# A change to a kernel

A Trainium2 kernel in raw Bass. Each change is traced through the code before it is run; then its result is given, and at the end why.

## The inputs

From the reference program:

~~~python
D_MODEL = 1024
BATCH = 1
SEQ = 1024
DEPTH = 1
CHUNK = 64
Q_BLOCK = 128
PLE_DIM = 256
DEEPNORM_ALPHA = (2 * DEPTH) ** 0.25
DEEPNORM_BETA = (8 * DEPTH) ** -0.25
LN_EPS = 1e-5
RMS_EPS = 1e-6
MIX_WIDTH = D_MODEL
HEAD_DIM = 64
POOL_WIDTH = MIX_WIDTH // 4
POOL_GROUPS = 4
POOL_GROUP_DIM = POOL_WIDTH // POOL_GROUPS
POOL_WINDOWS = (2, 4, 8, 16)
SSD_WIDTH = 3 * MIX_WIDTH // 8
SSD_HEADS = SSD_WIDTH // HEAD_DIM
SSD_GROUPS = 2
SSD_STATE = 128
SSD_CONV = 4
SSD_XBC_WIDTH = SSD_WIDTH + 2 * SSD_GROUPS * SSD_STATE
SB_WIDTH = MIX_WIDTH - POOL_WIDTH - SSD_WIDTH
SB_HEADS = SB_WIDTH // HEAD_DIM
COL_POOL = 0
COL_Z = COL_POOL + POOL_WIDTH
COL_XBC = COL_Z + SSD_WIDTH
COL_DT = COL_XBC + SSD_XBC_WIDTH
COL_Q = COL_DT + SSD_HEADS
COL_K = COL_Q + SB_WIDTH
COL_V = COL_K + SB_WIDTH
IN_COLS = COL_V + SB_WIDTH
D_FF = ((8 * D_MODEL // 3 + 255) // 256) * 256
FFN_CONV = 3
kernel_name = 'hybrid_pool_ssd_stickbreak_deepnorm_trunk'
_drawn_inputs = setup_inputs
def setup_inputs(seed: int = 0) -> dict:
    key = jax.random.key(seed)
    ks = jax.random.split(key, 26)
    def nrm(k, shape, scale):
        return jax.random.normal(k, shape, jnp.float32) * scale
    dt0 = jnp.exp(jax.random.uniform(ks[6], (DEPTH, SSD_HEADS), jnp.float32, np.log(1e-3), np.log(1e-1)))
    return {
        'x': nrm(ks[0], (BATCH, SEQ, D_MODEL), 1.0),
        'p': nrm(ks[1], (DEPTH, BATCH, SEQ, PLE_DIM), 1.0),
        'w_in': nrm(ks[2], (DEPTH, D_MODEL, IN_COLS), D_MODEL ** -0.5),
        'pool_w': nrm(ks[3], (DEPTH, POOL_GROUPS, POOL_GROUP_DIM, POOL_GROUP_DIM), POOL_GROUP_DIM ** -0.5),
        'pool_scale': 1.0 + nrm(ks[4], (DEPTH, POOL_WIDTH), 0.1),
        'ssd_conv_w': nrm(ks[5], (DEPTH, SSD_CONV, SSD_XBC_WIDTH), SSD_CONV ** -0.5),
        'ssd_conv_b': nrm(ks[7], (DEPTH, SSD_XBC_WIDTH), 0.01),
        'ssd_dt_bias': dt0 + jnp.log(-jnp.expm1(-dt0)),
        'ssd_a_log': jnp.log(jax.random.uniform(ks[8], (DEPTH, SSD_HEADS), jnp.float32, 1.0, 16.0)),
        'ssd_d': 1.0 + nrm(ks[9], (DEPTH, SSD_HEADS), 0.1),
        'ssd_norm_w': 1.0 + nrm(ks[10], (DEPTH, SSD_WIDTH), 0.05),
        'w_out': nrm(ks[11], (DEPTH, MIX_WIDTH, D_MODEL), MIX_WIDTH ** -0.5 * DEEPNORM_BETA),
        'ln1_g': 1.0 + nrm(ks[12], (DEPTH, D_MODEL), 0.05),
        'ln1_b': nrm(ks[13], (DEPTH, D_MODEL), 0.01),
        'ffn_w_up': nrm(ks[14], (DEPTH, D_MODEL, 2 * D_FF), D_MODEL ** -0.5),
        'ffn_conv_w': nrm(ks[15], (DEPTH, FFN_CONV, 2 * D_FF), FFN_CONV ** -0.5),
        'ffn_conv_b': nrm(ks[16], (DEPTH, 2 * D_FF), 0.01),
        'ffn_w_down': nrm(ks[17], (DEPTH, D_FF, D_MODEL), D_FF ** -0.5 * DEEPNORM_BETA),
        'ln2_g': 1.0 + nrm(ks[18], (DEPTH, D_MODEL), 0.05),
        'ln2_b': nrm(ks[19], (DEPTH, D_MODEL), 0.01),
        'ple_w_gate': nrm(ks[20], (DEPTH, D_MODEL, D_MODEL), D_MODEL ** -0.5),
        'ple_w_proj': nrm(ks[21], (DEPTH, PLE_DIM, D_MODEL), PLE_DIM ** -0.5 * DEEPNORM_BETA),
    }
def setup_inputs(seed=0):
    import zlib
    import numpy as np
    out = dict(_drawn_inputs(seed))
    spreads = {}
    factors = {'pool_scale': 2.836,
     'ssd_conv_b': 8.0,
     'ssd_d': 2.94,
     'ssd_norm_w': 3.986,
     'ln1_b': 5.434,
     'ffn_conv_b': 8.0,
     'ln2_b': 5.693}
    for name, (base, spread) in spreads.items():
        noise = np.random.default_rng([zlib.crc32(name.encode()), seed]).standard_normal(out[name].shape)
        drawn = base * np.exp(spread * noise) if base else spread * noise
        out[name] = __import__('jax').numpy.asarray(drawn.astype(out[name].dtype))
    for name, factor in factors.items():
        out[name] = (out[name] * factor).astype(out[name].dtype)
    return out
~~~

## The kernel

This version passes the check below. Parts that the changes do not touch are left out, as marked.

~~~python
from contextlib import ExitStack
import numpy as np
import concourse.bass as bass
from concourse import mybir
F32 = mybir.dt.float32
F32R = mybir.dt.float32r
I32 = mybir.dt.int32
SIGN = -2 ** 31
ALU = mybir.AluOpType
ACT = mybir.ActivationFunctionType
P = 128
D = 1024
S = 1024
HALF = 512
KT = D // P
MT = S // P
HEAD = 64
POOL_W = 256
SSD_W = 384
SSD_HEADS = 6
STATE = 128
CONV = 4
FF = 2816
FF_TILES = FF // P
PER_CHUNK = 2
CHUNKS = FF_TILES // PER_CHUNK
FF_CONV = 3
PLE_TILES = 2
ALPHA = 2.0 ** 0.25
LN_EPS = 1e-5
RMS_EPS = 1e-6
SCALE = HEAD ** -0.5
PAIRS = 3
BIG = 3.0e38
NEG = -3.0e4
COL_Z = POOL_W
COL_XBC = COL_Z + SSD_W
COL_DT = COL_XBC + SSD_W + 4 * STATE
COL_Q = COL_DT + SSD_HEADS
COL_K = COL_Q + 384
COL_V = COL_K + 384
H_TILES = ["x0", "x1", "x2", "B0", "B1", "C0", "C1", "z0", "z1", "z2", "p0", "p1"]
WINDOWS = [["v1", "q1", "k1", "x0", "x1", "x2"], ["v2", "q2", "k2", "B0", "B1", "C0"],
           ["dt", "C1", "z0", "z1", "z2", "p0", "p1"]]
IN_TILES = ["v0", "q0", "k0"] + [t for w in WINDOWS for t in w]
IN_COLS = {"q": COL_Q, "k": COL_K, "v": COL_V, "x": COL_XBC, "B": COL_XBC + SSD_W,
           "C": COL_XBC + SSD_W + 2 * STATE, "z": COL_Z, "p": 0}
TURNED = ["v0", "v1", "v2", "dt"]
UNITS = [("in", 0), ("in", 1)] + [("x", i) for i in range(KT)] + [("in", i) for i in range(2, len(IN_TILES))]
OUT_ORDER = [5, 6, 7, 0, 1, 3, 2, 4]
# ... lines 51 to 57 left out
UNIT = {u: n for n, u in enumerate(UNITS)}
RAWS = 2
RINGS = 3
RING_OF = {}
# ... lines 62 to 65 left out
TABLES = ["ident", "ones", "tri_le", "mask_lt", "cap_lt", "cap_le", "neg_ge", "neg_lt",
          "pool_cnt", "rms_0", "rms_1", "rms_2", "from_first", "from_last"]
STEPS = [(g, qh, kb, hd) for g in range(PAIRS) for qh in range(2)
         for kb in range(4 * qh + 3, -1, -1) for hd in range(2)]
NSTEP = len(STEPS)
PER_PAIR = NSTEP // PAIRS
def first_col(n):
    _, qh, kb, _ = STEPS[n]
    return max(0, P * kb - HALF * qh)
def on_diagonal(n):
    _, qh, kb, _ = STEPS[n]
    return kb >= 4 * qh
def ple_item(kind, j):
    return (2 * j if j > 1 else j) + (0 if kind == "gate" else 1 if j > 1 else 2)
def raw_place(n):
    return n if n < UNIT[("x", 0)] else n - KT
# ... lines 82 to 110 left out
PROLOGUE, BY_STEP = projection_plan()
PLACE = {}
for _it in PROLOGUE + [x[0] for s in BY_STEP for x in s]:
    PLACE[(_it[1], _it[2]) if _it[0] != "turn" else ("turn%d" % _it[1], _it[2])] = _it[3]
DONE_AT = [[it for it, part, parts in s if part == parts - 1] for s in BY_STEP]
STARTS = {}
for _s, _ps in enumerate(BY_STEP):
    for _it, _part, _parts in _ps:
        if _it[0] == "tile" and _it[2] == 0 and _part == 0:
            STARTS[IN_TILES.index(_it[1])] = _s
SPLIT_AT = {}
for _r in range(5, len(IN_TILES)):
    SPLIT_AT.setdefault(STARTS[_r - 2] + 1, []).append(_r)
CONV_AT = [26, 31, 36, 50, 54, 58, 63]
DT_AT = 57
SUMS_AT = 2 + next(s for s, d in enumerate(DONE_AT) if any(it[0] == "sums" for it in d))
BY_RING = {r: n for n, r in RING_OF.items()}
QK_ORDER = [(it[1], it[2]) for it in PROLOGUE + [i for d in DONE_AT for i in d]
            if it[0] == "tile" and it[1][0] in "qk"]
TASKS = ["xt0", "xt1", "xt2", "xt3", "bt0", "bt1", "st0", "st1", "st2", "st3", "cb0", "cb1", "cu0", "cu1",
         "cu2", "cu3", "yy0", "cu4", "cu5", "yy1", "po0", "po1", "yy2", "rm0", "sp0", "sp2"]
TAIL = TASKS.index("rm0")
def task_place(name):
    pairs = [t % 4 if t < TAIL else 2 + (t - TAIL) % 2 for t in range(len(TASKS))]
    t = TASKS.index(name)
    return pairs[t], pairs[:t].count(pairs[t])
DTN = MT * SSD_HEADS
PARAM_SIZES = {"conv_w": 28, "conv_b": 7, "pool_scale": 2, "pool_inv": 2, "ssd_d": 3, "norm_w": 3, "dt_bias": DTN,
               "a_log": DTN, "ln1_g": KT, "ln1_b": KT, "ff_w": 3 * 2 * FF_TILES, "ff_b": 2 * FF_TILES}
PARAMS, N_PARAMS = {}, 0
for _k, _n in PARAM_SIZES.items():
    PARAMS[_k] = N_PARAMS
    N_PARAMS += _n
def build(nc, ctx, a, out):
    kb = 1024
    top = [2 * kb]
    def put(name, shape, dt=F32, at=None):
        size = -(-4 * int(np.prod(shape[1:])) // 32) * 32
        if at is None:
            at = top[0]
            top[0] += size
        assert at + size <= 229368, (name, at, size)
        return nc.alloc_sbuf_tensor_at(name, shape, dt, offset=at)
    def sem(name):
        return ctx.enter_context(nc.semaphore(name))
# ... lines 156 to 167 left out
    xl = put("x_lo", [P, KT, S], F32R)
    mh = put("mix_hi", [P, KT, S], F32R, x0)
    ml = put("mix_lo", [P, KT, S], F32R, x0 + 32 * kb)
    xdt = put("x_dt", [P, MT, SSD_W], F32, x0 + 2 * 4 * kb)
# ... lines 172 to 175 left out
    def over(name, shape, first, dt=F32, of=0):
        assert first + (4 * int(np.prod(shape[1:])) + of * kb) / (4 * kb) <= 28, name
        return put(name, shape, dt, slot0 + (4 * first + of) * kb)
# ... lines 179 to 186 left out
    vt = over("v_t", [P, S], 12)
    zs = over("z_scaled", [P, 3, HALF], 18)
    sph = over("sp_hi", [P, 3, HALF], 18, F32R, 6)
    spl = over("sp_lo", [P, 3, HALF], 18, F32R, 12)
    na = over("neg_abs", [P, 2, HALF], 18, F32, 18)
    u = over("weights", [P, 2, HALF], 18, F32, 22)
    sp = over("softplus", [P, HALF], 18, F32, 26)
    sb = over("sb_out", [P, PAIRS, S], 25)
    cv = over("conv", [P, 7, S], 0)
    bn = over("b_natural", [P, 2, MT, P], 13)
    hs = over("states", [P, MT, SSD_W], 15)
    cb = over("cb", [P, 2, S], 18)
    wt = [over("decayed%d" % i, [P, 2, S], (20, 25)[i]) for i in range(2)]
# ... lines 200 to 222 left out
    ps = ctx.enter_context(nc.psum_tensor("ps", [P, 8, HALF], F32))
    def two(i):
        return ps[:, 2 * i:2 * i + 2, :].rearrange("p b n -> p (b n)")
    def table(name):
        return tab[:, TABLES.index(name), :]
    def param(name, i=0, n=1):
        c = PARAMS[name] + i
        return par[:, c:c + n]
# ... lines 231 to 235 left out
    split_done = sem("split_done")
# ... lines 237 to 245 left out
    pool_chain = sem("pool_chain")
# ... lines 247 to 249 left out
    d_full = sem("d_full")
    d_free = [sem("d_free%d" % i) for i in range(4)]
# ... lines 252 to 254 left out
    xw_done = sem("xw_done")
    hg_done, sq_done, nrm_done = sem("hg_done"), sem("sq_done"), sem("nrm_done")
    var_done, sqrt_done = sem("var_done"), sem("sqrt_done")
    rms_done = sem("rms_done")
    mixh = sem("mix_hi_done")
# ... lines 260 to 262 left out
    x_in, y_full, y_read, v_eps, v_sqrt = sem("x_in"), sem("y_full"), sem("y_read"), sem("v_eps"), sem("v_sqrt")
# ... lines 264 to 272 left out
    def meet(eng, k):
        eng.drain().then_inc(barrier, 1)
        eng.wait_ge(barrier, 4 * k)
    def wait_evacuated(eng, p):
        eng.wait_ge(p_free[p % 2], p // 2 + 1)
    def bank_of(p):
        return ps[:, p if p < 4 else p % 2, :]
    def unit_place(n, lo):
        kind, i = UNITS[n]
        if kind == "x":
            return (xl if lo else xh)[:, i, :]
        if kind == "out":
            return (ol if lo else oh)[i][:, :]
        if kind == "p":
            return (pl if lo else ph)[:, i, :]
        if kind == "proj":
            return (pwl if lo else pwh)[:, i, :]
        return (wl if lo else wh)[:, RING_OF[n] % RINGS, :]
    def wait_ring_free(eng, n, it=0):
        if n not in RING_OF or RING_OF[n] < RINGS:
            return
        kind, i = UNITS[BY_RING[RING_OF[n] - RINGS]]
        if kind == "in":
            eng.wait_ge(p_full, PLACE[(IN_TILES[i], 1)] + 1)
        elif kind == "gate":
            eng.wait_ge(u_full, ple_item("gate", i) + 1)
        elif kind == "up":
            eng.wait_ge(u_full, 2 * KT + i + 1 + 4 * it)
        else:
            eng.wait_ge(dn_full, 16 * (i // 2 + 1) + 16 * it)
    def unit_raw(n):
        return stage[:, UNITS[n][1], :] if UNITS[n][0] == "x" else raw[:, n % RAWS, :]
    def hi(n, it=0):
        if UNITS[n][0] == "x":
            nc.scalar.wait_ge(x_raw[UNITS[n][1]], 16)
        else:
            nc.scalar.wait_ge(raw_in[n % RAWS], 16 * (raw_place(n) // RAWS + 1) + 16 * 6 // RAWS * it)
        wait_ring_free(nc.scalar, n, it)
        nc.scalar.activation(unit_place(n, False), unit_raw(n), ACT.Copy).then_inc(hi_done, 1)
    def lo(n, it=0, eng=nc.vector):
        eng.wait_ge(hi_done, n + 1 + 6 * it)
        eng.tensor_tensor(unit_place(n, True), unit_raw(n), unit_place(n, False).bitcast(F32),
                                ALU.subtract).then_inc(split_done, 1)
    def per_head(row, c):
        return sm[:, row, c * SSD_HEADS:(c + 1) * SSD_HEADS].unsqueeze(2).broadcast_to([P, SSD_HEADS, HEAD])
    def heads(ap):
        return ap.rearrange("p (h d) -> p h d", h=SSD_HEADS)
    block = ctx.enter_context(nc.Block())
    @block.sync
    def _(eng):
        def unit_source(n):
            kind, i = UNITS[n]
            return a["u_" + kind][i]
        def load(n):
            if raw_place(n) >= RAWS:
                eng.wait_ge(split_done, n - RAWS + 1 if raw_place(n) >= 2 * RAWS else n - KT - RAWS + 1)
            eng.dma_start(raw[:, n % RAWS, :], unit_source(n)).then_inc(raw_in[n % RAWS], 16)
        def load_x(i):
            eng.dma_start(stage[:, i, :], unit_source(UNIT[("x", i)])).then_inc(x_raw[i], 16)
# ... lines 332 to 342 left out
        for m in range(MT):
            if m:
                eng.wait_ge(y_read, m)
            eng.dma_start(xn[:, :], a["x_nat"][m]).then_inc(x_in, 16)
            if m == 0:
# ... lines 348 to 355 left out
        with eng.Fori(0, CHUNKS - 2) as it:
            for j in range(6):
                n = n0 + j
                eng.wait_ge(split_done, n - RAWS + 1 + 6 * it)
                kind, i = UNITS[n]
                src = a["u_up"][i + 4 * it] if kind == "up" else a["u_down"][i + 2 * it]
# ... lines 362 to 370 left out
    def _(eng):
        mm = nc.tensor.matmul
        def three(dst, w_hi, w_lo, x_hi, x_lo, first, last):
            mm(dst, w_hi, x_hi, start=first, stop=False)
            mm(dst, w_hi, x_lo, start=False, stop=False)
            return mm(dst, w_lo, x_hi, start=False, stop=last)
        def piece(it, part, parts):
# ... lines 378 to 381 left out
            if kind == "tile":
# ... lines 383 to 385 left out
                if part == 0 and h == 0:
                    eng.wait_ge(split_done, n + 1)
                for kt in range(part * KT // parts, (part + 1) * KT // parts):
                    c = slice(kt * P, (kt + 1) * P)
# ... lines 390 to 419 left out
        def suffix(n):
            hd, c0 = STEPS[n][3], first_col(n)
            first = STEPS[n][2] == 4 * STEPS[n][1] + 3
            eng.wait_ge(lo_done, n + 1)
            dst = ps[:, 4 + hd, c0:]
            mm(dst, neg_ge[:, :], sph[:, n % 3, c0:], start=first, stop=False, skip_group_check=True)
            mm(dst, neg_ge[:, :], spl[:, n % 3, c0:], start=False, stop=True,
               skip_group_check=True).then_inc(tri_full, 1)
# ... lines 428 to 446 left out
        for kt in range(KT):
            eng.wait_ge(split_done, UNIT[("x", kt)] + 1)
            c = slice(kt * P, (kt + 1) * P)
            for kind, name, h, p in PROLOGUE[:4]:
                s_ = slice(h * HALF, (h + 1) * HALF)
                i = IN_TILES.index(name)
                last = three(bank_of(p), wh[:, i, c], wl[:, i, c], xh[:, kt, s_], xl[:, kt, s_],
                             kt == 0, kt == KT - 1)
                if kt == KT - 1:
# ... lines 456 to 471 left out
        def bank_pair(name):
            pair, before = task_place(name)
            if before and name[:2] == "sp":
                eng.wait_ge(var_done, 1)
            elif before:
                eng.wait_ge(d_free[pair], before)
            return two(pair)
        def turn(dst, src):
            return nc.tensor.transpose(dst, src, table("ident"))
        def evacuated(name):
            pair, before = task_place(name)
            eng.wait_ge(d_free[pair], before + 1)
        def out_rows(m, kts):
            if kts[0] == OUT_ORDER[0] and m < 2:
                pairs = [task_place(name) for name in TASKS]
                eng.wait_ge(d_free[m], max(b + 1 for q, b in pairs if q == m))
                eng.wait_ge(sb_split, 3)
            t = slice(m * P, (m + 1) * P)
            for kt in kts:
                eng.wait_ge(split_done, UNIT[("out", kt)] + 1)
                if kt < 2:
                    evacuated("po%d" % kt)
                elif kt < 5:
                    eng.wait_ge(ssd_split, (3, 2, 4).index(kt) + 1)
                for h in range(2):
                    c = slice(h * HALF, (h + 1) * HALF)
                    last = three(two(m % 2)[:, c], mh[:, kt, t], ml[:, kt, t], oh[kt][:, c], ol[kt][:, c],
                                 kt == OUT_ORDER[0], kt == OUT_ORDER[-1])
            return last
        for name in TASKS:
# ... lines 502 to 506 left out
            elif kind == "cb":
                eng.wait_ge(silu_done, 5 + i + 1)
            elif kind == "xt":
                eng.wait_ge(silu_done, 3)
            elif kind == "st":
                eng.wait_ge(xw_done, 2 * (i + 1))
                evacuated("bt1")
            elif kind == "yy":
                eng.wait_ge(wt_done, 2 * (i + 1))
                evacuated("st3")
            elif kind == "po":
                eng.wait_ge(pooled, 2)
            elif kind == "rm":
                out_rows(0, (5, 6, 7))
                eng.wait_ge(sq_done, 3)
            elif kind == "sp":
                if i == 0:
                    out_rows(1, (5, 6, 7))
                    for kt in (0, 1):
                        for m in range(2):
                            out_rows(m, (kt,))
            dst = bank_pair(name)
            if kind == "cu":
                for c in range(MT):
                    col = sm[:, 5, c * SSD_HEADS + i:c * SSD_HEADS + i + 1]
                    last = mm(dst[:, c * P:(c + 1) * P], col.broadcast_to([P, P]), table("tri_le"),
                              start=True, stop=True)
# ... lines 534 to 536 left out
            elif kind == "cb":
                for c in range(MT):
                    t = slice(c * P, (c + 1) * P)
                    last = mm(dst[:, t], cv[:, 3 + i, t], cv[:, 5 + i, t], start=True, stop=True)
            elif kind == "xt":
                for c in range(2):
                    for j in range(3):
                        last = turn(dst[:, c * HALF + j * P:c * HALF + (j + 1) * P],
                                    cv[:, j, (2 * i + c) * P:(2 * i + c + 1) * P])
            elif kind == "st":
                for c in range(2 if i < 3 else 1):
                    for g in range(2):
                        w = SSD_W // 2
                        last = mm(dst[:, c * HALF + g * w:c * HALF + (g + 1) * w], bn[:, g, 2 * i + c, :],
                                  xw[:, 2 * i + c, g * w:(g + 1) * w], start=True, stop=True)
            elif kind == "yy":
                for c in range(MT):
                    t = slice(c * P, (c + 1) * P)
                    for hd in range(2):
                        r = slice(HEAD * hd, HEAD * hd + HEAD)
                        f = slice((2 * i + hd) * HEAD, (2 * i + hd + 1) * HEAD)
                        mm(dst[r, t], xdt[:, c, f], wt[i % 2][:, hd, t], start=True, stop=False)
                        last = mm(dst[r, t], hs[:, c, f], ce[i % 2][:, hd, t], start=False, stop=True)
            elif kind == "po":
                for h in range(2):
                    s_ = slice(h * HALF, (h + 1) * HALF)
                    last = mm(dst[:, s_], pool_w[:, i, :], ht[:, 10 + i, s_], start=True, stop=True)
            elif kind == "rm":
                for h in range(2):
                    s_ = slice(h * HALF, (h + 1) * HALF)
                    for j in range(3):
                        last = mm(dst[:, s_], table("rms_%d" % j), cv[:, 3 + j, s_], start=j == 0, stop=j == 2)
            elif kind == "sp":
                for h in range(2):
                    s_ = slice(h * HALF, (h + 1) * HALF)
                    if i == 0:
                        eng.wait_ge(rms_done, h + 1)
                    last = mm(dst[:, s_], table("from_last" if i else "from_first"), tmp[:, s_],
                              start=True, stop=True)
            last.then_inc(d_full, 1)
        for kt in OUT_ORDER[5:]:
            for m in range(2):
                last = out_rows(m, (kt,))
                if kt == OUT_ORDER[-1]:
                    last.then_inc(y_full, 1)
        def back(m):
            eng.wait_ge(y_norm, m + 1)
            if m >= 2:
                eng.wait_ge(x1_done, m - 1)
            dst = two(2 + m % 2)
            for kt in range(KT):
                last = turn(dst[:, kt * P:(kt + 1) * P], yn[:, m % 2, kt * P:(kt + 1) * P])
            last.then_inc(t_full, 1)
        for m in range(MT):
            if m >= 2:
                eng.wait_ge(y_read, m - 1)
            if m >= 2:
                out_rows(m, OUT_ORDER).then_inc(y_full, 1)
            if m:
                back(m - 1)
        def column_tile(item, slot, n, it=0, halves=(0, 1)):
            eng.wait_ge(split_done, n + 1 + 6 * it)
            for h in halves:
                s_ = slice(h * HALF, (h + 1) * HALF)
                for kt in range(KT):
                    c = slice(kt * P, (kt + 1) * P)
                    last = three(two(item % 2)[:, s_], wh[:, slot, c], wl[:, slot, c], mh[:, kt, s_], ml[:, kt, s_],
                                 kt == 0, kt == KT - 1)
            if 1 in halves:
                last.then_inc(u_full, 1)
        def gate_item(j, halves=(0, 1)):
            n = UNIT[("gate", j)]
            column_tile(ple_item("gate", j), RING_OF[n] % RINGS, n, 0, halves)
        def proj_item(j):
            dst = two(ple_item("proj", j) % 2)
            c = slice(j * P, (j + 1) * P)
            for h in range(2):
                s_ = slice(h * HALF, (h + 1) * HALF)
                for i in range(PLE_TILES):
                    last = three(dst[:, s_], pwh[:, i, c], pwl[:, i, c], ph[:, i, s_], pl[:, i, s_],
                                 i == 0, i == PLE_TILES - 1)
            last.then_inc(u_full, 1)
        eng.wait_ge(x1_split, MT // 2)
        gate_item(0, (0,))
        back(MT - 1)
        eng.wait_ge(y_read, MT)
        gate_item(1, (0,))
        eng.wait_ge(x1_split, MT)
        gate_item(0, (1,))
        gate_item(1, (1,))
        eng.wait_ge(split_done, UNIT[("proj", 1)] + 1)
        for j in range(2):
            eng.wait_ge(sig_done, j + 1)
# ... lines 630 to 638 left out
        def up(t, n, it=0):
            if t == 0:
                eng.wait_ge(sig_done, KT)
            else:
                eng.wait_ge(u_free, 2 * KT + t - 1 + 4 * it)
            column_tile(2 * KT + t, RING_OF[n] % RINGS, n, it)
        def turn_back(m):
            if m in (0, MT // 2):
                eng.wait_ge(dn_added, 16 * (CHUNKS - 1) + 8 + 8 * (m // 4))
            if m == 0:
                eng.wait_ge(u_free, 2 * KT + 4 * CHUNKS)
            elif m >= 2:
                eng.wait_ge(o_nrm, m - 1)
            for kt in range(KT):
                last = turn(two(m % 2)[:, kt * P:(kt + 1) * P], acc[:, kt, m * P:(m + 1) * P])
            last.then_inc(o_full, 1)
        def down(n, d, it=0, by_half=False):
            hi_, lo_ = (h2h, h2l) if by_half else (hh, hl)
            def part(k, i, first, last):
                j, h = (k % 8, k // 8) if by_half else (k // 2, k % 2)
                s_, c = slice(h * HALF, (h + 1) * HALF), slice(j * P, (j + 1) * P)
                slot = (RING_OF[n] + i) % RINGS
                return three(ps[:, 4 + k % 4, :], wh[:, slot, c], wl[:, slot, c], hi_[:, i, s_], lo_[:, i, s_],
                             first, last)
            if by_half:
                eng.wait_ge(split_done, n + 1)
                eng.wait_ge(h_done, d // 8 + 2)
                for k in range(4):
                    eng.wait_ge(dn_added, d + k - 3)
                    part(k, 0, True, False)
            eng.wait_ge(split_done, n + 2 + 6 * it)
            eng.wait_ge(h_done, d // 8 + 2 + 2 * it)
            for k in range(16):
# ... lines 672 to 681 left out
        def chunk(c, n, it=0):
            up(4 * c, n, it)
            down(n + 1, 16 * (c - 1), it)
            for t in (1, 2, 3):
                up(4 * c + t, n + 2 + t, it)
# ... lines 687 to 697 left out
    def _(eng):
        act = nc.scalar.activation
        def evacuate(it):
# ... lines 701 to 709 left out
            elif name in H_TILES:
                if name == "p1":
                    for hh_ in range(2):
                        wait_evacuated(eng, PLACE[("turn3", hh_)])
                act(ht[:, H_TILES.index(name), s_], bank, ACT.Copy).then_inc(p_free[p % 2], 1)
            elif name in TURNED:
                g = TURNED.index(name)
                if g:
                    for hh_ in range(2):
                        wait_evacuated(eng, PLACE[("turn%d" % (g - 1), hh_)])
                act(vt[:, s_], bank, ACT.Copy).then_inc(p_free[p % 2], 1)
            else:
                g = int(name[1])
                act((qh if name[0] == "q" else kh)[g % 2][:, s_], bank, ACT.Copy).then_inc(qk_hi, 1)
        for n in range(UNIT[("in", 2)]):
            hi(n)
# ... lines 726 to 736 left out
        for n in range(-2, NSTEP + 1):
# ... lines 738 to 755 left out
            for r in SPLIT_AT.get(n, []):
                hi(UNIT[("in", r)])
            if n in CONV_AT:
                j = CONV_AT.index(n)
                for hh_ in range(2):
                    wait_evacuated(eng, PLACE[(H_TILES[j], hh_)])
# ... lines 762 to 775 left out
            if n >= 1 and STEPS[n - 1][2] == 0 and STEPS[n - 1][3] == 1:
                g, q_half = STEPS[n - 1][:2]
                eng.wait_ge(av_done, n)
                act(sb[:, g, q_half * HALF:(q_half + 1) * HALF], ps[:, 6 + q_half, :],
                    ACT.Copy).then_inc(o_out, 1)
            if n == NSTEP - 1:
# ... lines 782 to 785 left out
        def task(name):
            eng.wait_ge(d_full, TASKS.index(name) + 1)
            pair = task_place(name)[0]
            return two(pair), d_free[pair]
        for j in (3, 4):
            act(cv[:, j, :], cv[:, j, :], ACT.Silu).then_inc(silu_done, 1)
# ... lines 792 to 801 left out
        def exponents(h):
            eng.wait_ge(arg_done, h + 1)
            if h >= 4:
                eng.wait_ge(d_full, TASKS.index("yy0") + 1)
            elif h >= 2:
                eng.wait_ge(sb_split, 3)
                eng.wait_ge(d_full, TASKS.index("st3") + 1)
            act(wt[h // 2 % 2][:, h % 2, :], tmp[:, :], ACT.Exp).then_inc(wexp_done, 1)
            src, free = task("cu%d" % h)
            act(ce[h // 2 % 2][:, h % 2, :], src, ACT.Exp).then_inc(free, 1)
        def squared(i):
            eng.wait_ge(hg_done, i + 1)
            act(cv[:, 3 + i, :], cv[:, i, :], ACT.Square).then_inc(sq_done, 1)
        nc.scalar.preload_act_table_set("natural_log_exp_and_others")
        for h in range(SSD_HEADS):
            exponents(h)
        squared(0)
        for k in range(2):
            src, free = task("po%d" % k)
            act(mh[:, k, :], src, ACT.Copy, scale=param("pool_scale", k)).then_inc(mixh, 1)
        for k in (5, 6, 7):
            hi(UNIT[("out", k)])
        squared(1)
        nc.scalar.preload_act_table(ACT.Sqrt)
        squared(2)
        for k in (0, 1):
            hi(UNIT[("out", k)])
        eng.wait_ge(var_done, 1)
        act(tmp[:, :], tmp[:, :], ACT.Sqrt).then_inc(sqrt_done, 1)
        for k, unit in enumerate(OUT_ORDER[5:]):
            hi(UNIT[("out", unit)])
            i = (1, 0, 2)[k]
            eng.wait_ge(nrm_done, k + 1)
            act(mh[:, 2 + i, :], cv[:, i, :], ACT.Copy).then_inc(mixh, 1)
        def gain_bias(m):
            eng.wait_ge(t_full, m + 1)
            for kt in range(KT):
                last = act(acc[:, kt, m * P:(m + 1) * P], two(2 + m % 2)[:, kt * P:(kt + 1) * P], ACT.Identity,
                           scale=param("ln1_g", kt), bias=param("ln1_b", kt))
            last.then_inc(x1_done, 1)
        hi(UNIT[("gate", 0)])
        hi(UNIT[("gate", 1)])
        for m in range(MT):
            eng.wait_ge(v_eps, m + 1)
            act(st[:, m, 15:16], st[:, m, 14:15], ACT.Sqrt).then_inc(v_sqrt, 1)
            if m:
                gain_bias(m - 1)
        for i in range(PLE_TILES):
            hi(UNIT[("p", i)])
        gain_bias(MT - 1)
        for i in range(PLE_TILES):
            hi(UNIT[("proj", i)])
        hi(UNIT[("gate", 2)])
        for j in range(KT):
            item = ple_item("gate", j)
            eng.wait_ge(u_full, item + 1)
            if j >= 2:
                eng.wait_ge(u_free, 2 * j - 2)
            act(sig[:, j % 2, :], two(item % 2), ACT.Sigmoid).then_inc(sig_done, 1)
            hi(UNIT[("gate", j + 3)] if j + 3 < KT else FFN0 + j + 3 - KT)
        def tap(c, t, it=0):
            item = 2 * KT + 4 * c + t
            eng.wait_ge(u_full, item + 1 + 4 * it)
            if c or t >= 2:
                eng.wait_ge(h_done, 2 * c + t // 2 + 2 * it)
            w, b = PARAMS["ff_w"] + 3 * (4 * c + t) + 2, PARAMS["ff_b"] + 4 * c + t
            act(cf[:, t % 2, :], two(item % 2), ACT.Identity, scale=column(w, 12, it),
                bias=column(b, 4, it)).then_inc(tap_ff, 1)
        def column(c, step, it):
            return par[:, c:c + 1] if isinstance(it, int) else par[:, bass.ds(c + step * it, 1)]
        def gate(c, i, it=0):
            eng.wait_ge(u_free, 2 * KT + 4 * c + 2 * i + 1 + 4 * it)
            act(cf[:, 0, :], cf[:, 0, :], ACT.Silu).then_inc(silu_ff, 1)
        hi(FFN0 + 3)
        tap(0, 0)
        gate(0, 0)
        tap(0, 1)
        hi(FFN0 + 4)
        tap(0, 2)
        gate(0, 1)
        hi(FFN0 + 5)
        tap(0, 3)
        hi(FFN0 + 6)
        def chunk(c, n, it=0):
            tap(c, 0, it)
            hi(n + 3, it)
            gate(c, 0, it)
            hi(n + 4, it)
            hi(n + 5, it)
            tap(c, 1, it)
            hi(n + 6, it)
            tap(c, 2, it)
            gate(c, 1, it)
            hi(n + 7, it)
            tap(c, 3, it)
            hi(n + 8, it)
        n1 = FFN0 + 4
        chunk(1, n1)
# ... lines 900 to 902 left out
        tap(c, 0)
        hi(n + 3)
        gate(c, 0)
        tap(c, 1)
        hi(n + 4)
        tap(c, 2)
        gate(c, 1)
        hi(n + 5)
        tap(c, 3)
        hi(n + 6)
        hi(n + 7)
        for m in range(MT):
            eng.wait_ge(o_eps, m + 1)
# ... lines 916 to 922 left out
    def _(eng):
        v = nc.vector
        chained = [0]
        def link(ins):
            chained[0] += 1
            ins.then_inc(dve_chain, 1)
            eng.wait_ge(dve_chain, chained[0])
        def evacuate(it):
            kind, name, h, p = it
# ... lines 932 to 944 left out
            elif kind == "tile" and name[0] in "qk":
                g, s_ = int(name[1]), slice(h * HALF, (h + 1) * HALF)
                eng.wait_ge(qk_hi, QK_ORDER.index((name, h)) + 1)
                hi_, lo_ = (qh, ql) if name[0] == "q" else (kh, kl)
                v.tensor_tensor(lo_[g % 2][:, s_], bank_of(p), hi_[g % 2][:, s_].bitcast(F32),
# ... lines 950 to 1013 left out
                link(v.scalar_tensor_tensor(out=sm[:, 3, :], in0=sm[:, 0, :], scalar=0.0, in1=sm[:, 2, :],
                                            op0=ALU.max, op1=ALU.add))
                v.scalar_tensor_tensor(out=sm[:, 5, :], in0=sm[:, 3, :], scalar=-1.0, in1=sm[:, 4, :],
                                       op0=ALU.mult, op1=ALU.mult).then_inc(dt_v, 1)
        meet(eng, 1)
        def task(name):
            eng.wait_ge(d_full, TASKS.index(name) + 1)
            pair = task_place(name)[0]
            return two(pair), d_free[pair]
        def evacuated(name):
            pair, before = task_place(name)
            eng.wait_ge(d_free[pair], before + 1)
        v.memset(hs[:, 0, :], 0.0)
        for g in range(PAIRS):
            v.tensor_copy(mh[:, 5 + g, :], sb[:, g, :]).then_inc(mixh, 1)
        eng.wait_ge(dt_a, 4)
        for k in range(4):
            src, free = task("xt%d" % k)
            for c in range(2):
                ch = 2 * k + c
                ins = v.tensor_tensor(heads(xdt[:, ch, :]), heads(src[:, c * HALF:c * HALF + SSD_W]),
                                      per_head(3, ch), ALU.mult)
                (ins.then_inc(free, 1) if c else ins.then_inc(xdt_done, 1))
        def argument(h):
            src, _ = task("cu%d" % h)
            if h:
                eng.wait_ge(wexp_done, h)
            for c in range(MT):
                t = slice(c * P, (c + 1) * P)
                ins = v.scalar_tensor_tensor(out=tmp[:, t], in0=src[:, t],
                                             scalar=sm[:, 6, c * SSD_HEADS + h:c * SSD_HEADS + h + 1],
                                             in1=table("cap_le"), op0=ALU.subtract, op1=ALU.min)
            ins.then_inc(arg_done, 1)
        def decayed(h):
            g = h // 3
            w, c_ = wt[h // 2 % 2][:, h % 2, :], ce[h // 2 % 2][:, h % 2, :]
            eng.wait_ge(wexp_done, h + 1)
            v.tensor_tensor(w, w, cb[:, g, :], ALU.mult)
            evacuated("cu%d" % h)
            v.tensor_tensor(c_, c_, cv[:, 5 + g, :], ALU.mult).then_inc(wt_done, 1)
        def gated(i):
            src, free = task("yy%d" % i)
            eng.wait_ge(silu_done, 10)
            v.scalar_tensor_tensor(out=cv[:, i, :], in0=cv[:, i, :], scalar=param("ssd_d", i), in1=src,
                                   op0=ALU.mult, op1=ALU.add).then_inc(free, 1)
            evacuated("yy%d" % i)
            v.tensor_tensor(cv[:, i, :], cv[:, i, :], ht[:, 7 + i, :], ALU.mult).then_inc(hg_done, 1)
        for k in range(4):
            src, free = task("st%d" % k)
            for c in range(2 if k < 3 else 1):
                ch = 2 * k + c
                link(v.tensor_tensor(heads(hs[:, ch + 1, :]), heads(hs[:, ch, :]), per_head(9, ch), ALU.mult))
                ins = v.tensor_tensor(hs[:, ch + 1, :], hs[:, ch + 1, :], src[:, c * HALF:c * HALF + SSD_W], ALU.add)
                if c or k == 3:
                    ins.then_inc(free, 1)
                    evacuated("st%d" % k)
                else:
                    link(ins)
        argument(0)
        argument(1)
        decayed(0)
        argument(2)
        decayed(1)
        argument(3)
        decayed(2)
        gated(0)
        argument(4)
        decayed(3)
        argument(5)
        decayed(4)
        gated(1)
        decayed(5)
        for k in range(2):
            src, free = task("po%d" % k)
            eng.wait_ge(mixh, 4 + k)
            v.scalar_tensor_tensor(out=ml[:, k, :], in0=src, scalar=param("pool_scale", k),
                                   in1=mh[:, k, :].bitcast(F32), op0=ALU.mult, op1=ALU.subtract).then_inc(free, 1)
        gated(2)
        eng.wait_ge(split_done, UNIT[("out", 0)])
        for k in (0, 1):
            lo(UNIT[("out", k)])
        def normalised(k):
            i = (1, 0, 2)[k]
            src = task("sp%d" % i)[0] if k else tmp[:, :]
            v.scalar_tensor_tensor(out=cv[:, i, :], in0=cv[:, i, :], scalar=param("norm_w", i), in1=src,
                                   op0=ALU.mult, op1=ALU.mult).then_inc(nrm_done, 1)
        def mix_lo(k):
            i = (1, 0, 2)[k]
            eng.wait_ge(mixh, 6 + k)
            v.tensor_tensor(ml[:, 2 + i, :], cv[:, i, :], mh[:, 2 + i, :].bitcast(F32),
                            ALU.subtract).then_inc(ssd_split, 1)
        src, free = task("rm0")
        v.tensor_scalar(tmp[:, :], src, 1.0 / (SSD_W // 2), RMS_EPS, ALU.mult, ALU.add).then_inc(var_done, 1)
        eng.wait_ge(sqrt_done, 1)
        for h in range(2):
            s_ = slice(h * HALF, (h + 1) * HALF)
            v.reciprocal(tmp[:, s_], tmp[:, s_]).then_inc(rms_done, 1)
        eng.wait_ge(rms_done, 2)
        normalised(0)
        lo(UNIT[("out", OUT_ORDER[5])])
        mix_lo(0)
        normalised(1)
        lo(UNIT[("out", OUT_ORDER[6])])
        mix_lo(1)
        normalised(2)
        lo(UNIT[("out", OUT_ORDER[7])])
        mix_lo(2)
        lo(UNIT[("gate", 0)])
        lo(UNIT[("gate", 1)])
        def statistics(m, rows):
            v.bn_stats(st[:, m, 0:6], rows[:, 0:HALF])
            link(v.bn_stats(st[:, m, 6:12], rows[:, HALF:D]))
            link(v.bn_aggr(st[:, m, 12:14], st[:, m, 0:12]))
            return v.tensor_scalar(st[:, m, 14:15], st[:, m, 13:14], LN_EPS, None, ALU.add)
        def split_x1(m):
            eng.wait_ge(x1_done, m + 1)
            t = slice(m * P, (m + 1) * P)
            link(v.tensor_copy(mh[:, :, t], acc[:, :, t]))
            v.tensor_tensor(ml[:, :, t], acc[:, :, t], mh[:, :, t].bitcast(F32), ALU.subtract).then_inc(x1_split, 1)
        for m in range(MT):
            eng.wait_ge(y_full, m + 1)
            eng.wait_ge(x_in, 16 * (m + 1))
            if m >= 2:
                eng.wait_ge(t_full, m - 1)
            v.scalar_tensor_tensor(out=yn[:, m % 2, :], in0=xn[:, :], scalar=ALPHA, in1=two(m % 2),
                                   op0=ALU.mult, op1=ALU.add).then_inc(y_read, 1)
            eng.wait_ge(y_read, m + 1)
            statistics(m, yn[:, m % 2, :]).then_inc(v_eps, 1)
            if m:
                split_x1(m - 1)
            eng.wait_ge(v_sqrt, m + 1)
            link(v.reciprocal(st[:, m, 15:16], st[:, m, 15:16]))
            v.tensor_scalar(yn[:, m % 2, :], yn[:, m % 2, :], st[:, m, 12:13], st[:, m, 15:16], ALU.subtract,
                            ALU.mult).then_inc(y_norm, 1)
        for i in range(PLE_TILES):
            lo(UNIT[("p", i)])
        split_x1(MT - 1)
        for i in range(PLE_TILES):
            lo(UNIT[("proj", i)])
        lo(UNIT[("gate", 2)])
        for j in range(KT):
            item = ple_item("proj", j)
            eng.wait_ge(sig_done, j + 1)
            eng.wait_ge(u_full, item + 1)
            v.tensor_tensor(sig[:, j % 2, :], sig[:, j % 2, :], two(item % 2), ALU.mult).then_inc(u_free, 1)
            eng.wait_ge(u_free, 2 * j + 1)
            v.scalar_tensor_tensor(out=acc[:, j, :], in0=acc[:, j, :], scalar=ALPHA, in1=sig[:, j % 2, :],
                                   op0=ALU.mult, op1=ALU.add).then_inc(u_free, 1)
            lo(UNIT[("gate", j + 3)] if j + 3 < KT else FFN0 + j + 3 - KT)
        def column(c, step, it):
            return par[:, c:c + 1] if isinstance(it, int) else par[:, bass.ds(c + step * it, 1)]
        def conv(c, t, it=0):
            item = 2 * KT + 4 * c + t
            src = two(item % 2)
            w = PARAMS["ff_w"] + 3 * (4 * c + t)
            eng.wait_ge(tap_ff, 4 * c + t + 1 + 4 * it)
            v.scalar_tensor_tensor(out=cf[:, t % 2, 1:], in0=src[:, :S - 1], scalar=column(w + 1, 12, it),
                                   in1=cf[:, t % 2, 1:], op0=ALU.mult, op1=ALU.add).then_inc(tap_mid, 1)
            eng.wait_ge(tap_mid, 4 * c + t + 1 + 4 * it)
            v.scalar_tensor_tensor(out=cf[:, t % 2, 2:], in0=src[:, :S - 2], scalar=column(w, 12, it),
                                   in1=cf[:, t % 2, 2:], op0=ALU.mult, op1=ALU.add).then_inc(u_free, 1)
        def product(c, i, it=0):
            eng.wait_ge(silu_ff, 2 * c + i + 1 + 2 * it)
            eng.wait_ge(u_free, 2 * KT + 4 * c + 2 * i + 2 + 4 * it)
            v.tensor_tensor(hf[:, :], cf[:, 0, :], cf[:, 1, :], ALU.mult).then_inc(prod_mid, 1)
            eng.wait_ge(prod_mid, 2 * (2 * c + i) + 1 + 4 * it)
            last = c == CHUNKS - 1
            hi_, lo_ = (h2h, h2l) if last else (hh, hl)
            if c and not last:
                eng.wait_ge(dn_full, 16 * c + 16 * it)
            v.tensor_copy(hi_[:, i, :], hf[:, :]).then_inc(prod_mid, 1)
            eng.wait_ge(prod_mid, 2 * (2 * c + i) + 2 + 4 * it)
            v.tensor_tensor(lo_[:, i, :], hf[:, :], hi_[:, i, :].bitcast(F32), ALU.subtract).then_inc(h_done, 1)
        def add_down(c, it=0, by_half=False, ks=range(16)):
            for k in ks:
                eng.wait_ge(dn_full, 16 * c + k + 1 + 16 * it)
                j, h = (k % 8, k // 8) if by_half else (k // 2, k % 2)
                dst = acc[:, j, h * HALF:(h + 1) * HALF]
                if k == 0:
                    eng.wait_ge(u_free, 2 * KT)
                    if c:
                        eng.wait_ge(dn_added, 16 * c + 16 * it)
                v.tensor_tensor(dst, dst, ps[:, 4 + k % 4, :], ALU.add).then_inc(dn_added, 1)
# ... lines 1197 to 1242 left out
        def gain(m):
            eng.wait_ge(o_nrm, m + 1)
            v.tensor_tensor(on[:, m % 4, :], on[:, m % 4, :], lng[:, :], ALU.mult).then_inc(o_gain, 1)
# ... lines 1246 to 1257 left out
    @block.gpsimd
    def _(eng):
        g = nc.gpsimd
        chained = [0]
        def link(ins):
            chained[0] += 1
            ins.then_inc(pool_chain, 1)
            eng.wait_ge(pool_chain, chained[0])
        def doubled(dst, src, k, rows):
            g.tensor_copy(dst[rows, :k], src[rows, :k])
            link(g.tensor_tensor(dst[rows, k:], src[rows, k:], src[rows, :S - k], ALU.add))
        meet(eng, 1)
        eng.wait_ge(dt_a, 4)
        for ch in range(MT):
            if ch % 2:
                eng.wait_ge(d_free[task_place("xt%d" % (ch // 2))[0]], 1)
            else:
                eng.wait_ge(xdt_done, ch // 2 + 1)
            g.tensor_tensor(heads(xw[:, ch, :]), heads(xdt[:, ch, :]), per_head(8, ch),
                            ALU.mult).then_inc(xw_done, 1)
        for k in range(PAIRS):
            eng.wait_ge(mixh, k + 1)
            g.tensor_tensor(ml[:, 5 + k, :], sb[:, k, :], mh[:, 5 + k, :].bitcast(F32),
                            ALU.subtract).then_inc(sb_split, 1)
        every, upper, lower = slice(0, P), slice(HEAD, P), slice(0, HEAD)
        for i in range(2):
            x_ = ht[:, 10 + i, :]
            doubled(pa, ht[:, 10 + i, :], 1, every)
            s_, d_, k = pa, pb, 2
            if i == 1:
                doubled(pb, pa, 2, every)
                doubled(pa, pb, 4, every)
                k = 8
            g.tensor_copy(pb[lower, :], pa[lower, :])
            doubled(pb, pa, k, upper)
            link(g.tensor_tensor(pb[:, 0:16], pb[:, 0:16], table("pool_cnt")[:, 16 * i:16 * i + 16], ALU.mult))
            link(g.tensor_scalar(pb[:, :], pb[:, :], param("pool_inv", i), None, ALU.mult))
            g.tensor_tensor(x_, pb[:, :], x_, ALU.subtract).then_inc(pooled, 1)
            eng.wait_ge(pooled, i + 1)
        for k in OUT_ORDER[:3]:
            lo(UNIT[("out", k)], eng=g)
        eng.wait_ge(ln_in, 32)
        for m in range(MT):
            eng.wait_ge(o_gain, m + 1)
            g.tensor_tensor(on[:, m % 4, :], on[:, m % 4, :], lnb[:, :], ALU.add).then_inc(o_bias, 1)
def _tiles(w):
    n = w.shape[1] // P
    return w.reshape(KT, P, n, P).transpose(2, 1, 0, 3).reshape(n, P, D)
def _tables():
    i, j = np.arange(P)[:, None], np.arange(P)[None, :]
    one = lambda c: np.broadcast_to(c, (P, P)).astype(np.float32)
    cnt = np.ones((P, P), np.float32)
# ... lines 1310 to 1319 left out
def _columns(v):
    return v.reshape(-1, P).T
def kernel(**inputs):
# ... lines 1323 to 1335 left out
    for k in range(4):
        r = slice(HEAD * (k % 2), HEAD * (k % 2) + HEAD)
        pool[r, k // 2, r] = g["pool_w"][0, k]
    pool_inv = np.repeat(np.array([[1 / 2, 1 / 8], [1 / 4, 1 / 16]], np.float32), HEAD, axis=0)
    lanes = lambda v, n: np.broadcast_to(np.tile(v, n), (P, n * len(v)))
# ... lines 1341 to 1358 left out
    aps = {k: nc.dram_tensor(k, v.shape, mybir.dt.from_np(v.dtype), kind="ExternalInput").ap()
           for k, v in arrays.items()}
    out = nc.dram_tensor("out", (S, D), F32, kind="ExternalOutput").ap()
# ... lines 1362 to 1366 left out
~~~

## The check

Each version is built for the chip and then run in the instruction-level simulator with its race detector on. The run must end, and the outputs must be finite and agree with the reference within bounds. A version can fail by a data race, a semaphore race, a deadlock, NaN or inf, wrong values, a read of memory that it has not written, or a refusal by the build. The simulator fills memory that was never written with NaN and refuses most reads of bytes that still belong to an earlier tile.

## Change 1, to the kernel above

~~~diff
--- before.py
+++ after.py
@@ -127,7 +127,7 @@
 BY_RING = {r: n for n, r in RING_OF.items()}
 QK_ORDER = [(it[1], it[2]) for it in PROLOGUE + [i for d in DONE_AT for i in d]
             if it[0] == "tile" and it[1][0] in "qk"]
-TASKS = ["xt0", "xt1", "xt2", "xt3", "bt0", "bt1", "st0", "st1", "st2", "st3", "cb0", "cb1", "cu0", "cu1",
+TASKS = ["xt0", "xt1", "bt0", "bt1", "xt2", "xt3", "st0", "st1", "st2", "st3", "cb0", "cb1", "cu0", "cu1",
          "cu2", "cu3", "yy0", "cu4", "cu5", "yy1", "po0", "po1", "yy2", "rm0", "sp0", "sp2"]
 TAIL = TASKS.index("rm0")
 def task_place(name):
@@ -517,8 +517,7 @@
             elif kind == "po":
                 eng.wait_ge(pooled, 2)
             elif kind == "rm":
-                out_rows(0, (5, 6, 7))
-                eng.wait_ge(sq_done, 3)
+                eng.wait_ge(sq_done, 2)
             elif kind == "sp":
                 if i == 0:
                     out_rows(1, (5, 6, 7))
@@ -562,9 +561,12 @@
                     s_ = slice(h * HALF, (h + 1) * HALF)
                     last = mm(dst[:, s_], pool_w[:, i, :], ht[:, 10 + i, s_], start=True, stop=True)
             elif kind == "rm":
-                for h in range(2):
-                    s_ = slice(h * HALF, (h + 1) * HALF)
-                    for j in range(3):
+                for j in range(3):
+                    if j == 2:
+                        out_rows(0, (5, 6, 7))
+                        eng.wait_ge(sq_done, 3)
+                    for h in range(2):
+                        s_ = slice(h * HALF, (h + 1) * HALF)
                         last = mm(dst[:, s_], table("rms_%d" % j), cv[:, 3 + j, s_], start=j == 0, stop=j == 2)
             elif kind == "sp":
                 for h in range(2):
@@ -587,13 +589,11 @@
             for kt in range(KT):
                 last = turn(dst[:, kt * P:(kt + 1) * P], yn[:, m % 2, kt * P:(kt + 1) * P])
             last.then_inc(t_full, 1)
-        for m in range(MT):
-            if m >= 2:
-                eng.wait_ge(y_read, m - 1)
-            if m >= 2:
-                out_rows(m, OUT_ORDER).then_inc(y_full, 1)
-            if m:
-                back(m - 1)
+        for m in range(2, MT):
+            eng.wait_ge(y_read, m - 1)
+            out_rows(m, OUT_ORDER).then_inc(y_full, 1)
+            back(m - 2)
+        back(MT - 2)
         def column_tile(item, slot, n, it=0, halves=(0, 1)):
             eng.wait_ge(split_done, n + 1 + 6 * it)
             for h in halves:
@@ -816,14 +816,16 @@
         for h in range(SSD_HEADS):
             exponents(h)
         squared(0)
+        eng.wait_ge(d_full, TASKS.index("yy1") + 1)
+        hi(UNIT[("out", 5)])
+        hi(UNIT[("out", 6)])
         for k in range(2):
             src, free = task("po%d" % k)
             act(mh[:, k, :], src, ACT.Copy, scale=param("pool_scale", k)).then_inc(mixh, 1)
-        for k in (5, 6, 7):
-            hi(UNIT[("out", k)])
         squared(1)
+        hi(UNIT[("out", 7)])
+        squared(2)
         nc.scalar.preload_act_table(ACT.Sqrt)
-        squared(2)
         for k in (0, 1):
             hi(UNIT[("out", k)])
         eng.wait_ge(var_done, 1)
@@ -844,8 +846,9 @@
         for m in range(MT):
             eng.wait_ge(v_eps, m + 1)
             act(st[:, m, 15:16], st[:, m, 14:15], ACT.Sqrt).then_inc(v_sqrt, 1)
-            if m:
-                gain_bias(m - 1)
+            if m >= 2:
+                gain_bias(m - 2)
+        gain_bias(MT - 2)
         for i in range(PLE_TILES):
             hi(UNIT[("p", i)])
         gain_bias(MT - 1)
@@ -1023,9 +1026,6 @@
         def evacuated(name):
             pair, before = task_place(name)
             eng.wait_ge(d_free[pair], before + 1)
-        v.memset(hs[:, 0, :], 0.0)
-        for g in range(PAIRS):
-            v.tensor_copy(mh[:, 5 + g, :], sb[:, g, :]).then_inc(mixh, 1)
         eng.wait_ge(dt_a, 4)
         for k in range(4):
             src, free = task("xt%d" % k)
@@ -1062,6 +1062,8 @@
             src, free = task("st%d" % k)
             for c in range(2 if k < 3 else 1):
                 ch = 2 * k + c
+                if ch == 0:
+                    eng.wait_ge(pool_chain, 1)
                 link(v.tensor_tensor(heads(hs[:, ch + 1, :]), heads(hs[:, ch, :]), per_head(9, ch), ALU.mult))
                 ins = v.tensor_tensor(hs[:, ch + 1, :], hs[:, ch + 1, :], src[:, c * HALF:c * HALF + SSD_W], ALU.add)
                 if c or k == 3:
@@ -1070,6 +1072,8 @@
                 else:
                     link(ins)
         argument(0)
+        for g in range(PAIRS):
+            v.tensor_copy(mh[:, 5 + g, :], sb[:, g, :]).then_inc(mixh, 1)
         argument(1)
         decayed(0)
         argument(2)
@@ -1089,9 +1093,8 @@
             v.scalar_tensor_tensor(out=ml[:, k, :], in0=src, scalar=param("pool_scale", k),
                                    in1=mh[:, k, :].bitcast(F32), op0=ALU.mult, op1=ALU.subtract).then_inc(free, 1)
         gated(2)
-        eng.wait_ge(split_done, UNIT[("out", 0)])
-        for k in (0, 1):
-            lo(UNIT[("out", k)])
+        eng.wait_ge(split_done, UNIT[("out", 7)])
+        lo(UNIT[("out", 7)])
         def normalised(k):
             i = (1, 0, 2)[k]
             src = task("sp%d" % i)[0] if k else tmp[:, :]
@@ -1102,8 +1105,10 @@
             eng.wait_ge(mixh, 6 + k)
             v.tensor_tensor(ml[:, 2 + i, :], cv[:, i, :], mh[:, 2 + i, :].bitcast(F32),
                             ALU.subtract).then_inc(ssd_split, 1)
+        lo(UNIT[("out", 0)])
         src, free = task("rm0")
         v.tensor_scalar(tmp[:, :], src, 1.0 / (SSD_W // 2), RMS_EPS, ALU.mult, ALU.add).then_inc(var_done, 1)
+        lo(UNIT[("out", 1)])
         eng.wait_ge(sqrt_done, 1)
         for h in range(2):
             s_ = slice(h * HALF, (h + 1) * HALF)
@@ -1139,12 +1144,14 @@
                                    op0=ALU.mult, op1=ALU.add).then_inc(y_read, 1)
             eng.wait_ge(y_read, m + 1)
             statistics(m, yn[:, m % 2, :]).then_inc(v_eps, 1)
-            if m:
-                split_x1(m - 1)
+            if 2 <= m < MT - 1:
+                split_x1(m - 2)
             eng.wait_ge(v_sqrt, m + 1)
             link(v.reciprocal(st[:, m, 15:16], st[:, m, 15:16]))
             v.tensor_scalar(yn[:, m % 2, :], yn[:, m % 2, :], st[:, m, 12:13], st[:, m, 15:16], ALU.subtract,
                             ALU.mult).then_inc(y_norm, 1)
+        split_x1(MT - 3)
+        split_x1(MT - 2)
         for i in range(PLE_TILES):
             lo(UNIT[("p", i)])
         split_x1(MT - 1)
@@ -1267,10 +1274,13 @@
             g.tensor_copy(dst[rows, :k], src[rows, :k])
             link(g.tensor_tensor(dst[rows, k:], src[rows, k:], src[rows, :S - k], ALU.add))
         meet(eng, 1)
+        g.memset(hs[:, 0, :], 0.0).then_inc(pool_chain, 1)
+        chained[0] += 1
         eng.wait_ge(dt_a, 4)
         for ch in range(MT):
             if ch % 2:
-                eng.wait_ge(d_free[task_place("xt%d" % (ch // 2))[0]], 1)
+                pair, before = task_place("xt%d" % (ch // 2))
+                eng.wait_ge(d_free[pair], before + 1)
             else:
                 eng.wait_ge(xdt_done, ch // 2 + 1)
             g.tensor_tensor(heads(xw[:, ch, :]), heads(xdt[:, ch, :]), per_head(8, ch),
@@ -1294,7 +1304,7 @@
             link(g.tensor_scalar(pb[:, :], pb[:, :], param("pool_inv", i), None, ALU.mult))
             g.tensor_tensor(x_, pb[:, :], x_, ALU.subtract).then_inc(pooled, 1)
             eng.wait_ge(pooled, i + 1)
-        for k in OUT_ORDER[:3]:
+        for k in OUT_ORDER[:2]:
             lo(UNIT[("out", k)], eng=g)
         eng.wait_ge(ln_in, 32)
         for m in range(MT):
~~~

### Trace

1. Hunks in order.
 - TASKS: bt0, bt1 move ahead of xt2, xt3. Touches PSUM pairs, `d_full` indices, `d_free`.
 - PE "rm": waits `sq_done` 2, runs j outermost, puts `out_rows(0, (5, 6, 7))` and `sq_done` 3 before j=2.
 - PE loop: `back` runs two rows behind `out_rows`.
 - ACT: waits `d_full` of yy1, then splits out5, out6 ahead of po; out7 after squared(1); Sqrt preload after squared(2).
 - ACT: `gain_bias` two rows behind.
 - DVE: memset of `hs[:, 0, :]` leaves; `pool_chain` wait enters at ch 0; `mh[:, 5+g]` copies follow `argument(0)`.
 - DVE: lo of out7 arrives; lo of out0 before rm0, out1 after the variance.
 - DVE: `split_x1` two rows behind, 5 and 6 after the loop.
 - Pool: memset of hs, xw waits by `before + 1`, lo of only out5 and out6.

2. Pairs by hand. t=0..5 gives xt0:0, xt1:1, bt0:2, bt1:3, xt2:0 (before 1), xt3:1 (before 1). From st0 (t=6, pair 2) every index is as before; rm0 is t=23, pair 2, before 6; sp0 pair 3; sp2 pair 2. Is xt2 overwriting xt0 unread? `eng.wait_ge(d_free[pair], before)` asks 1 of `d_free[0]`, incremented by DVE's last xt0 read. Closed. `evacuated("bt1")` asks `d_free[3]` >= 1, bt1's own evacuation; `evacuated("st3")` asks 3 of pair 1 (xt1, xt3, st3). The counts hold. ACT's evacuation lines for bt and the bt wait are left out; through `task` they would follow the names.

3. Pool's odd chunks: ch=1 asks `d_free[0]`>=1, ch=3 `d_free[1]`>=1, ch=5 `d_free[0]`>=2, ch=7 `d_free[1]`>=2. The old constant 1 would have been too low for 5 and 7; the new expression names exactly xt2 and xt3. st0 cannot start until `xw_done` 2, and st2 (the next pair-0 user) waits for 6.

4. Could moving xt2 behind an evacuation make a cycle? xt2 needs DVE's xt0, which needs `dt_a` 4. The old bt0 used pair 0 with before 1 and so hung on that same event; now bt0 needs nothing from DVE. No new cycle.

5. hs memset on Pool: SBUF only, so legal. Who sees it? DVE waits `pool_chain` 1 before reading `hs[:, 0, :]`. PE reads `hs[:, 0]` in yy after `evacuated("st3")`, which follows DVE's wait. Earlier tenants of slot 15 end at `meet(eng, 1)`. `chained[0] += 1` makes the first `link` wait for 2, matching. Can a later Pool increment meet DVE's wait? The first `link` lies after `mixh` 1..3, and DVE raises `mixh` only after its `pool_chain` wait. The semaphore is ordered.

6. `mixh` copies after `argument(0)`. sb is slots 25-27 and wt[1] is 25-26; is sb overwritten early? `exponents(2)` waits `sb_split` 3, raised by Pool after `mixh` 3. Cycle? `argument(1)` needs wexp 1, `exponents(1)` has no `sb_split` wait, and the copies stand before `argument(1)`. ACT's po increments of `mixh` (4, 5) follow `sb_split` 3, so Pool's waits remain unambiguous. mh tiles 5-7 are at x0+20..32 KiB; xdt occupies 8..20 KiB. Disjoint.

7. Early hi of out5 and out6. Before, `po1` full guarded them; now yy1 full does. This proves that PE has finished wt[1] and ce[1]; po and yy2 may still run. The placement of `oh`, `ol`, `pa`, `pb` is left out, so whether these tiles touch `ht[:, 10 + i]` or the pool buffers cannot be settled from the print. ol5 and ol6 are written by Pool itself after its pooling. The explicit yy1 wait fits tiles laid over wt[1]/ce[1]. This is the residual risk.

8. The split chain. Loads need `split_done` up to unit n-2. hi(7) needs out5's lo (Pool), which needs hi(5), already issued. DVE waits `split_done` = UNIT[out 7], meaning Pool finished out5 and out6, then adds out7, out0, out1 itself. Increments from two engines are therefore ordered. This assumes out units follow OUT_ORDER, as the old code's slice also did. hi(1)'s load needs out7's lo, which DVE issues after gated(2); ACT's squared(2) needs hg_done 3, also from gated(2). DVE's lo(1) after the variance needs hi(1), which ACT issues before its `var_done` wait. No cycle.

9. PE "rm": `bank_pair` asks `d_free[2]`>=6, satisfied by gated(2) reading yy2. j=0 starts banks 4 and 5; `out_rows(0)` runs in banks 0 and 1; j=2 closes banks 4 and 5. The Trainium skill (PSUM page) says a first matmul clears bits only over its own bank and quadrants, so the open sums survive. `out_rows(0)` asks `d_free[0]`>=6: xt0, xt2, st2, cu0, yy0, po0 make 6. It needs out7's lo, issued by DVE before it waits for rm0. cv[3], cv[4] are covered by `sq_done` 2, cv[5] by 3. Square ran before under the same exp set in squared(0), so moving the preload strands nothing.

10. Deferred back, first trips. DVE m=0,1 reach `y_norm` 2 without PE's back. PE m=2: `y_read` 1, out_rows(2), back(0), `t_full` 1. DVE m=2 asks `y_full` 3 and `t_full` 1: met. It raises `v_eps` 3; ACT does sqrt(2), gain_bias(0); DVE split_x1(0) gets `x1_done` 1, then `y_norm` 3. Middle, m=4: PE back(2) needs `y_norm` 3 and `x1_done` 1, both present; DVE needs `t_full` 3 from it. Last, m=7: DVE asks `t_full` 6 = back(5), whose `x1_done` 4 came at ACT m=5. back(6) asks `y_norm` 7 and `x1_done` 5 (ACT m=6). Then gain_bias 5, 6 and splits 5, 6.

11. Is two(0) free for `gate_item(0, (0,))`? back(6) waited `y_norm` 7, after row 6 was read. mh columns 0-3 are covered by `x1_split` 4. back(7) needs `x1_done` 6, gain_bias(5). DVE splits are 0..4 in the loop, then 5, 6, 7: all eight once. ACT's hi(p) needs gate splits already made, and gain_bias(7) waits on back(7), which needs nothing from p. split_x1(m) rewrites mh columns of row m only, after `y_full` for that row. yn[m%2] is protected by `t_full` m-1. Pair 2+m%2 is protected by `x1_done` m-1.

12. Weighing. No printed line yields a race, cycle or wrong count. The riskiest new access is ACT's write of oh5/oh6 before po, held by `eng.wait_ge(d_full, TASKS.index("yy1") + 1)`; its sufficiency depends on unseen placement. Next is xt2 into pair 0, closed by `d_free[0]` >= 1. The forecast is a pass; were it to fail, a data race at oh5/oh6 would be likeliest.

Verdict before the run: it passes the check (chance of passing: 85 in 100).

### Result

The version passed the check.

## Why change 1 passed

A near version failed with a data race:

~~~text
RaceCondition: Single-core race (core 0)
READ(x_dt_63) without proper synchronization with prior op WRITE(x_dt_63) which is DVE instruction #532, but this READ is only synchronized with DVE instructions through #531.
Prior Instruction I-7839 : DVE TensorTensor out=[dt.float32@x_dt_63_set+1920:[[3072, 128], [1, 384]]] in=[dt.float32@ps_set+512:[[4096, 128], [1, 384]], dt.float32@small_57_set+174:[[480, 128], [1, 6], [0, 64]]] op=AluOpType.mult  update:S[d_free0]++1
[cut]
~~~

From that version to this one:

~~~diff
--- before.py
+++ after.py
@@ -1280,5 +1280,6 @@
         for ch in range(MT):
             if ch % 2:
-                eng.wait_ge(d_free[task_place("xt%d" % (ch // 2))[0]], 1)
+                pair, before = task_place("xt%d" % (ch // 2))
+                eng.wait_ge(d_free[pair], before + 1)
             else:
                 eng.wait_ge(xdt_done, ch // 2 + 1)
~~~

The reordered `TASKS` could most easily have broken Pool's wait for the odd chunks of `xdt`. Before the change xt0 to xt3 sat in pairs 0 to 3 with nothing ahead of them, so `d_free[...] >= 1` named the right evacuation. Now xt2 and xt3 are second in pairs 0 and 1. The lines `pair, before = task_place(...)` and `eng.wait_ge(d_free[pair], before + 1)` ask for 1, 1, 2, 2 at chunks 1, 3, 5, 7.

The near version kept the constant 1. At chunk 5, `d_free[0] >= 1` was already met by xt0. The message fits exactly: the prior write I-7839 is at `x_dt` element 1920 = 5 × 384, reads PSUM from element 512 (second bank of pair 0) and updates `d_free0`. The read was synchronised only through DVE #531, matching chunk 4's `xdt_done` 3, while the write is #532. Chunk 7 had the same fault with `d_free[1]`, though the printed part of the message does not report it.

The deciding rule comes from the code and the message: for a counting wait on a pair's counter to cover a write that increments it, the count must reach the producer's own increment in that pair's sequence.

The other moved orders also hold in the printed lines: `pool_chain` 1 guards the Pool memset, and `x1_done` and `t_full` fit the two-row delay.

On a chip. No chip run of this version is shown, and a pass in the simulator leaves that open.

The trace in hindsight. The forecast was right. Step 3 decided it: it took chunk 5 to `d_free[0]` >= 2 and chunk 7 to `d_free[1]` >= 2 and said the old constant would be too low for both. The near run confirms this for chunk 5. Step 7 left open whether the yy1 wait covers out5 and out6, because the placement of those tiles is left out; the pass settles that doubt for the simulator only. Step 2 took the bt evacuation lines, and step 8 the order of the out units, from lines not printed.

To carry over. When a task list that fixes buffer rotation is reordered, recompute every wait on the per-buffer release counters, in particular those with a literal count on another engine, since a task that is no longer first in its buffer needs a higher value.
